# A change to a kernel

A Trainium2 kernel in raw Bass. Each change is traced through the code before it is run; then its result is given, and at the end why.

## The inputs

From the reference program:

~~~python
D_MODEL = 1024
BATCH = 1
SEQ = 512
DEPTH = 2
N_EVEN = (DEPTH + 1) // 2
N_ODD = DEPTH // 2
ALPHA = (2.0 * DEPTH) ** 0.25
BETA = (8.0 * DEPTH) ** -0.25
LN_EPS = 1e-5
NEG_INF = -1e30
D_S5 = D_MODEL // 2
S5_GROUP = 16
S5_GROUPS = D_S5 // S5_GROUP
S5_STATE = 64
DT_MIN = 0.001
DT_MAX = 0.1
D_CONV = D_MODEL // 2
CONV_WIDTH = 31
EVEN_IN = D_S5 + 2 * D_CONV
HEAD_DIM = 64
N_HEADS = D_MODEL // HEAD_DIM
N_KV_HEADS = 4
GQA = N_HEADS // N_KV_HEADS
CMP_LEN = 32
CMP_STRIDE = 16
SEL_LEN = 64
N_SELECT = 16
WINDOW = 512
Q_BLOCK = 64
FORCE_BONUS = 1e4
ROPE_THETA = 10000.0
Q_WIDTH = N_HEADS * HEAD_DIM
KV_WIDTH = N_KV_HEADS * HEAD_DIM
GATE_WIDTH = 3 * N_HEADS
ODD_IN = Q_WIDTH + 6 * KV_WIDTH + GATE_WIDTH
N_EXPERTS = 64
TOP_K = 8
D_EXPERT = D_MODEL // 4
D_SHARED = D_MODEL // 4
ROUTE_SCALE = 2.5
EXPERT_BLOCK = 128
kernel_name = "s5_conformer_nsa_moe_hybrid"
~~~

The reference program's inputs, by name, type and shape:

~~~text
x: float32 [1, 512, 1024]
ev_w_in: float32 [1, 1024, 1536]
ev_b_in: float32 [1, 1536]
s5_lam_re: float32 [1, 32, 64]
s5_lam_im: float32 [1, 32, 64]
s5_log_dt: float32 [1, 32]
s5_b_re: float32 [1, 32, 64, 16]
s5_b_im: float32 [1, 32, 64, 16]
s5_c_re: float32 [1, 32, 16, 64]
s5_c_im: float32 [1, 32, 16, 64]
s5_d: float32 [1, 32, 16]
s5_w_glu: float32 [1, 512, 512]
s5_b_glu: float32 [1, 512]
cv_w: float32 [1, 31, 512]
cv_b: float32 [1, 512]
cv_ln_g: float32 [1, 512]
cv_ln_b: float32 [1, 512]
ev_w_out: float32 [1, 1024, 1024]
od_w_in: float32 [1, 1024, 2608]
cmp_w_k: float32 [1, 32, 64, 64]
cmp_w_v: float32 [1, 32, 64, 64]
cmp_pe_k: float32 [1, 32, 64]
cmp_pe_v: float32 [1, 32, 64]
od_w_out: float32 [1, 1024, 1024]
ln1_g: float32 [2, 1024]
ln1_b: float32 [2, 1024]
ln2_g: float32 [2, 1024]
ln2_b: float32 [2, 1024]
router_w: float32 [2, 1024, 64]
router_b: float32 [2, 64]
ex_w_gate: float32 [2, 64, 1024, 256]
ex_w_up: float32 [2, 64, 1024, 256]
ex_w_down: float32 [2, 64, 256, 1024]
sh_w_gate: float32 [2, 1024, 256]
sh_w_up: float32 [2, 1024, 256]
sh_w_down: float32 [2, 256, 1024]
~~~

## The kernel

This version passes the check below. Parts that the changes do not touch are left out, as marked.

~~~python
from contextlib import ExitStack
import numpy as np
from concourse import mybir
from concourse.bass import IndirectOffsetOnAxis, ds
BF16 = mybir.dt.bfloat16
F32, F32R, U32, I32 = mybir.dt.float32, mybir.dt.float32r, mybir.dt.uint32, mybir.dt.int32
ALU, ACT, AX = mybir.AluOpType, mybir.ActivationFunctionType, mybir.AxisListType
class Names:
    pass
P = 128
SEQ, D, NT = 512, 1024, 4
KC = D // P
E, TOPK, DE = 64, 8, 256
HC = DE // P
ALPHA, EPS, ROUTE_SCALE = 4.0 ** 0.25, 1e-5, 2.5
HP = P // 2
STEPS, SLOTS = 3, 4
MIN_ROUNDS, MAX_ROUNDS = SEQ * TOPK // P // SLOTS, 31
# ... lines 19 to 21 left out
class Part:
    def __init__(self, nc, name):
        self.nc, self.name, self.stack, self.sems = nc, name, ExitStack(), []
    def __enter__(self):
        return self
    def __exit__(self, *exc):
        done = self.stack.__exit__(*exc)
        if exc[0] is None and self.sems:
            self.nc.clear_and_free_semaphores(self.sems)
            self.nc.all_engine_barrier()
        return done
    def sb(self, name, shape, dtype=F32):
        return self.stack.enter_context(self.nc.sbuf_tensor(f"{self.name}_{name}", shape, dtype))
    def ps(self, name, shape, dtype=F32):
        return self.stack.enter_context(self.nc.psum_tensor(f"{self.name}_{name}", shape, dtype))
    def sem(self, name):
        self.sems.append(self.nc.alloc_semaphore(f"{self.name}_{name}"))
        return self.sems[-1]
class Chain:
    def __init__(self, sem):
        self.sem, self.count = sem, 0
    def mark(self, instruction):
        instruction.then_inc(self.sem, 1)
        self.count += 1
        return self.count
    def link(self, engine, instruction):
        engine.wait_ge(self.sem, self.mark(instruction))
def emit_transposes(pe, x_sb, ident, banks, done, evacuated):
    for c in range(KC):
        if c >= 2:
            pe.wait_ge(evacuated[c % 2], c // 2)
        for i in range(NT):
            mm = pe.transpose(banks[c % 2][:, i * P:(i + 1) * P],
                              x_sb[:, i, :].rearrange("t (k c) -> t c k", c=KC)[:, c, :], ident)
        mm.then_inc(done, 1)
# ... lines 57 to 63 stand in the diff
        owner_id = s.sb("owner_id", [1, NBT], I32)
        last_round = s.sb("last_round", [E, 1], I32)
        per_slot = 2 * KC * DE + HC * D
        weights = s.sb("weights", [P, (SLOTS - 1) * per_slot])
        wide = g.wide[:].rearrange("p k d -> p (k d)")
        spaces = [weights[:, j * per_slot:(j + 1) * per_slot] for j in range(SLOTS - 1)] + [wide[:, 0:per_slot]]
# ... lines 70 to 88 left out
        scores, biased, rest, sel, gate, pos = [early[:, q * NT * E:(q + 1) * NT * E].rearrange("p (i e) -> p i e", i=NT) for q in range(6)]
        posT, selT, gateT = [early[0:E, 6 * NT * E + q * SEQ:6 * NT * E + (q + 1) * SEQ] for q in range(3)]
        flat_xgT = xgT[:].rearrange("p k t -> p (k t)")
        rw = flat_xgT[:, 0:KC * E].rearrange("p (c e) -> p c e", c=KC)
        gleft = flat_xgT[:, KC * E:KC * E + NT * NBT].rearrange("p (i b) -> p i b", i=NT)
        rb = s.sb("rb", [P, E])
        top = s.sb("top", [P, NT, 8])
# ... lines 96 to 103 left out
        large, small, spilt = s.sb("large", [E, NBT]), s.sb("small", [E, NBT]), s.sb("spilt", [E, NBT])
        owner, ownbase, below = s.sb("owner", [E, NBT]), s.sb("ownbase", [E, NBT]), s.sb("below", [E, NBT])
# ... lines 106 to 113 stand in the diff
        nchunk_ready, incl_done, owner_ready = s.sem("nchunk_ready"), s.sem("incl_done"), s.sem("owner_ready")
        ids_done, below_ready, rank_done = s.sem("ids_done"), s.sem("below_ready"), s.sem("rank_done")
# ... lines 116 to 131 left out
        half_done, folded, summed, stored = s.sem("half_done"), s.sem("folded"), s.sem("summed"), s.sem("stored")
        adds = Chain(s.sem("adds"))
        dve_steps = Chain(s.sem("dve_steps"))
        block = s.stack.enter_context(nc.Block())
        def load_gu(sp, e, j):
            for k, src in enumerate((w["ex_w_gate"], w["ex_w_up"])):
                sp.dma_start(wgu[j][:, k], src[layer, ds(e, 1)].rearrange("o (p c) f -> p (o c) f", c=KC)).then_inc(gu_landed[j], 16)
        def load_dn(sp, e, j):
            sp.dma_start(wdn[j][:, :, :], w["ex_w_down"][layer, ds(e, 1)].rearrange("o (p c) n -> p (o c) n", c=HC)).then_inc(dn_landed[j], 16)
        def rounds(eng):
            eng.wait_ge(owners, 2)
            last = eng.value_load(last_round[0:1, 0:1], min_val=MIN_ROUNDS - 1, max_val=MAX_ROUNDS - 1)
# ... lines 144 to 156 left out
            return k == STEPS - 1 and not (type(t) is int and t < 0)
        def later(t, k, n):
# ... lines 159 to 172 stand in the diff
                load_gu(sp, e, j)
                load_dn(sp, e, j)
# ... lines 175 to 217 left out
            if out is None:
                sp.wait_ge(summed, 1)
                g.load_wide(sp, w["od_w_in_heads"].rearrange("(p c) f -> p c f", c=KC)[:, :, 0:D])
            else:
                for i in range(NT):
                    norm.wait_tile(sp, i)
# ... lines 224 to 226 left out
        def _(pool):
# ... lines 228 to 261 left out
            for t, last in rounds(pool):
                for k in range(STEPS):
                    if not last:
                        gather_next(t, k)
# ... lines 266 to 280 stand in the diff
                for k in range(a, b):
                    mm = pe.matmul(bG[:, :], g.xT[:, k, i * P:(i + 1) * P], sgu[:, :, k, :],
                                   start=(k == 0), stop=(k == KC - 1))
                if b == KC:
                    mm.then_inc(sh_gu_done, 1)
# ... lines 286 to 354 left out
            def down(t, k):
# ... lines 356 to 366 left out
                for half in range(2):
                    cols = slice(half * 512, (half + 1) * 512)
                    for n in range(HC):
                        if not paired(t, k):
                            mm = pe.matmul(bY[half][:, :], hidT[:, n, :], wdn[j][:, n, cols], start=(n == 0), stop=(n == HC - 1))
                        else:
                            for h in range(2):
# ... lines 374 to 382 stand in the diff
                    pe.matmul(bS[:, i * E:(i + 1) * E], c["ones"], sel[:, j, :], start=False, stop=(j == i - 1))
# ... lines 384 to 394 stand in the diff
                pe.transpose(bX[0][0:E, i * P:(i + 1) * P], pos[:, i, :], c["ident"])
                mm = pe.transpose(bX[1][0:E, i * P:(i + 1) * P], gate[:, i, :], c["ident"])
            mm.then_inc(tt_done, 1)
# ... lines 398 to 404 stand in the diff
                pe.matmul(bX[0][:, i * NBT:(i + 1) * NBT], posT[:, i * P:(i + 1) * P], owner[:], start=True, stop=False)
                pe.matmul(bX[0][:, i * NBT:(i + 1) * NBT], c["negones"][0:E, :], ownbase[:], start=False, stop=True)
                mm = pe.matmul(bX[1][:, i * NBT:(i + 1) * NBT], gateT[:, i * P:(i + 1) * P], owner[:], start=True, stop=True)
            mm.then_inc(tab_done, 1)
            pe.wait_ge(below_ready, 1)
# ... lines 410 to 417 stand in the diff
            slot_list(-1, 2)
            shared_gate_up(2, 0, 4)
            slot_list(0, 0)
            shared_gate_up(2, 4, 8)
# ... lines 422 to 425 left out
            shared_gate_up(3, 0, 8)
# ... lines 427 to 449 left out
            for i in range(NT):
                if i >= 2:
                    pe.wait_ge(folded, i - 1)
                for r in range(ON_PE):
                    pe.wait_ge(landed[i][r // 2], 16)
                    for h in range(2):
                        mm = pe.matmul(bsum[i % 2][h][:, :], c["ident"], pieces[4 * i + r // 2][:, r % 2, h * 512:(h + 1) * 512],
                                       start=(r == 0), stop=(r == ON_PE - 1))
# ... lines 458 to 468 stand in the diff
                    act.wait_ge(sh_hid_ready, i)
                act.activation(sil[:], bG[:, 0:DE], ACT.Silu).then_inc(sh_silu_ready, 1)
            def shared_copy_hidden(i):
# ... lines 472 to 474 left out
                act.activation(hidT[:].rearrange("p c t -> p (c t)"), bH[:, 0:DE], ACT.Copy).then_inc(sh_hidT_ready, 1)
            def copy_rows(t, k):
                act.wait_ge(xT_done, step_no(t, k) + 1)
                act.activation(xgT[:, 0:4, :].rearrange("p k t -> p (k t)"), bX[0][:, :], ACT.Copy).then_inc(xT_a, 1)
# ... lines 479 to 484 left out
            def copy_hidden(t, k):
                act.wait_ge(hidT_done, step_no(t, k) + 1)
                act.activation(hidT[:].rearrange("p c t -> p (c t)"), bH[:, 0:DE], ACT.Copy).then_inc(hidT_ready, 1)
            def scale(t, k):
# ... lines 489 to 493 left out
                act.activation(y[k][:, 0:512], bY[0][:, :], ACT.Copy, scale=sgate[k][:, 0:1]).then_inc(y_a, 1)
            shared_silu(0)
            act.wait_ge(tab_done, 1)
            act.activation(entry[:, :, :, 6], bX[1][:, 0:NT * NBT].rearrange("p (i b) -> p i b", i=NT), ACT.Copy).then_inc(gate_hi, 1)
            act.wait_ge(rank_done, 1)
            act.activation(entry[:, :, :, 5], bL[:, 0:NT * NBT].rearrange("p (i b) -> p i b", i=NT), ACT.Copy).then_inc(tables, 1)
# ... lines 500 to 513 left out
            for t, last in rounds(act):
                for k in range(STEPS):
                    copy_hidden(t, k)
                    if not last or k + 1 < STEPS:
                        silu(*later(t, k, 1))
                    if not last or k + 2 < STEPS:
                        copy_rows(*later(t, k, 2))
                    scale(t, k)
            for i in range(NT):
# ... lines 523 to 531 stand in the diff
                    dve.wait_ge(sh_hidT_done, i)
                dve.tensor_tensor(hid[:], sil[:], bG[:, DE:2 * DE], ALU.mult).then_inc(sh_hid_ready, 1)
            def shared_sum(i):
# ... lines 535 to 537 left out
                for h in range(2):
                    cols = slice(h * 512, (h + 1) * 512)
                    last = dve.scalar_tensor_tensor(g.x[:, i, cols], g.x[:, i, cols], ALPHA, bY[h][:, :],
                                                    ALU.mult, ALU.add)
                last.then_inc(acc_ready, 1)
            def one_hot(t, k):
# ... lines 544 to 546 left out
                if not paired(t, k):
                    dve.tensor_tensor(hot[:], c["slotno"].unsqueeze(1).to_broadcast([P, NT, P]),
                                      posb[:, :, ds(slot(t, k), 1)].to_broadcast([P, NT, P]), ALU.is_equal).then_inc(hot_ready, 1)
                else:
                    for h in range(2):
                        last = dve.tensor_tensor(hot2[h][:, :, HP * h:HP * h + HP], c["slotno"][:, 0:HP].unsqueeze(1).to_broadcast([P, NT, HP]),
                                                 posb[:, :, ds(slot(t, k) + h, 1)].to_broadcast([P, NT, HP]), ALU.is_equal)
                    last.then_inc(hot_ready, 1)
            def take_list(t, k):
# ... lines 556 to 560 left out
                dve.tensor_scalar(free1[:], bL[:, 9:10], 1.0, c["negtrash"], ALU.subtract, ALU.mult).then_inc(listed_ready, 1)
                dve.wait_ge(listed_ready, b + 1)
                dve.tensor_tensor(idx[k][:], listed[k][:, 0:2], free1[:].to_broadcast([P, 2]), ALU.add).then_inc(idx_ready, 1)
# ... lines 564 to 570 left out
            def copy_rows(t, k):
                dve.wait_ge(xT_done, step_no(t, k) + 1)
                dve.tensor_copy(xgT[:, 4:8, :].rearrange("p k t -> p (k t)"), bX[1][:, :]).then_inc(xT_v, 1)
# ... lines 574 to 579 left out
            def scale(t, k):
# ... lines 581 to 584 left out
                    dve.wait_ge(scattered[k], 16 * uses(t, k))
                dve.tensor_scalar(y[k][:, 512:1024], bY[1][:, :], sgate[k][:, 0:1], None, ALU.mult).then_inc(y_v, 1)
# ... lines 587 to 601 stand in the diff
            dve.tensor_reduce(nchunk[:], over[:], AX.X, ALU.add).then_inc(nchunk_ready, 1)
            dve.tensor_tensor(pos.rearrange("p i e -> p (i e)"), bS[:, 0:NT * E],
                              sel.rearrange("p i e -> p (i e)"), ALU.mult).then_inc(pos_ready, 1)
            link(dve.tensor_tensor(gate, scores, sel, ALU.mult))
            link(dve.tensor_reduce(gsum[:], gate, AX.X, ALU.add))
            link(dve.reciprocal(ginv[:], gsum[:]))
            for i in range(NT):
                last = dve.tensor_scalar(gate[:, i, :], gate[:, i, :], ginv[:, i:i + 1], ROUTE_SCALE, ALU.mult, ALU.mult)
            last.then_inc(gate_ready, 1)
# ... lines 611 to 621 left out
            dve.wait_ge(dve_steps.sem, dve_steps.count - 1)
# ... lines 623 to 630 left out
            link(dve.tensor_tensor(small[:], small[:], spilt[:], ALU.add))
            dve.tensor_tensor(owner[:], large[:], small[:], ALU.add).then_inc(owner_ready, 1)
# ... lines 633 to 639 stand in the diff
            dve.wait_ge(tt_done, 1)
            dve.tensor_copy(posT, bX[0][0:E, :]).then_inc(tt_ready, 1)
            dve.tensor_copy(gateT, bX[1][0:E, :]).then_inc(tt_ready, 1)
            dve.tensor_scalar(selT, bX[0][0:E, :], 0.5, None, ALU.is_gt).then_inc(tt_ready, 1)
            dve.wait_ge(tab_done, 1)
            dve.tensor_copy(posb[:, :, 0:NBT], bX[0][:, 0:NT * NBT].rearrange("p (i b) -> p i b", i=NT)).then_inc(tables, 1)
            gates = bX[1][:, 0:NT * NBT].rearrange("p (i b) -> p i b", i=NT)
# ... lines 647 to 693 left out
            for i in range(NT):
                dve.wait_ge(half_done, i + 1)
                for h in range(2):
                    cols = slice(h * 512, (h + 1) * 512)
                    last = adds.mark(dve.tensor_tensor(g.x[:, i, cols], g.x[:, i, cols], bsum[i % 2][h][:, :], ALU.add))
                dve.wait_ge(adds.sem, last)
                dve.sem_inc(folded, 1)
                for r in range(ON_PE, TOPK):
                    if r < TOPK - 1:
                        adds.link(dve, add_row(i, r))
                    else:
                        add_row(i, r).then_inc(summed, 1)
                dve.wait_ge(summed, i + 1)
# ... lines 707 to 743 left out
def make_wide(nc, g):
    g.wide = nc.alloc_sbuf_tensor("wide", [P, KC, D], F32)
    g.wide_landed = nc.alloc_semaphore("wide_landed")
    loads = []
    def load_wide(sp, source):
        loads.append(source)
# ... lines 750 to 776 stand in the diff
    def dve_tile(self, dve, i):
        for h in range(2):
            last = self.steps.mark(dve.bn_stats(self.stats[:, i, h, :], self.g.x[:, i, h * 512:(h + 1) * 512]))
        dve.wait_ge(self.steps.sem, last)
        dve.bn_aggr(self.mv[:, i, :], self.stats[:, i, :, :]).then_inc(self.mv_ready, 1)
        dve.wait_ge(self.mv_ready, i + 1)
        dve.scalar_tensor_tensor(self.g.x[:, i, :], self.g.x[:, i, :], self.mv[:, i, 0:1], self.gamma[:],
# ... lines 784 to 846 stand in the diff
LC = P // GS
NCH = SEQ // LC
NPAIR = (TAPS + 1) // 2
# ... lines 850 to 854 left out
for _name, _n in (("b_in", 12), ("b_glu", 4), ("cv_b", 4), ("ln_g", 4), ("ln_b", 4), ("taps", CT * 2 * NPAIR),
# ... lines 856 to 858 left out
NCOLS = COLS["ident2"][1]
# ... lines 860 to 874 left out
def even_mixer(nc, g, w, yT):
    with Part(nc, "even") as outer:
        e = Names()
        cols = outer.sb("cols", [P, NCOLS])
        e.cols = cols
# ... lines 880 to 893 left out
def even_in_project(nc, g, w, e):
    with Part(nc, "evin") as s:
# ... lines 896 to 904 left out
        bank = [s.ps(f"bank{k}", [P, 512]) for k in range(8)]
        win_landed = [s.sem(f"win_landed{k}") for k in range(3)]
        cols_loaded, bc_loaded, cleared, bdiag_ready = s.sem("cols_loaded"), s.sem("bc_loaded"), s.sem("cleared"), s.sem("bdiag_ready")
        xt_done, xt_a, xt_v = s.sem("xt_done"), s.sem("xt_copied_act"), s.sem("xt_copied_dve")
        done, u_ready, u_stored, u_moved = s.sem("product_done"), s.sem("u_ready"), s.sem("u_stored"), s.sem("u_moved")
# ... lines 910 to 914 left out
        dve_steps = Chain(s.sem("dve_steps"))
        col = e.col
        block = s.stack.enter_context(nc.Block())
# ... lines 918 to 920 left out
        def _(sp):
# ... lines 922 to 924 left out
            sp.dma_start(e.cols[:], w["columns"]).then_inc(cols_loaded, 16)
# ... lines 926 to 941 left out
        def _(pool):
            pool.memset(e.bdiag[:], 0.0).then_inc(cleared, 1)
            for k in range(2):
                pool.memset(e.h2[k][:, :, 0:TAPS - 1], 0.0).then_inc(cleared, 1)
                pool.memset(e.h2[k][:, :, TAPS - 2 + SEQ], 0.0).then_inc(cleared, 1)
            pool.wait_ge(cleared, 5)
            pool.wait_ge(bc_loaded, 32)
            for q in range(2):
                for k in range(2):
                    pool.tensor_copy(e.bdiag[HP * q:HP * q + HP, :, k, GS * q:GS * q + GS], e.b[HP * q:HP * q + HP, k]).then_inc(bdiag_ready, 1)
# ... lines 952 to 1033 left out
        def _(dve):
# ... lines 1035 to 1126 left out
            for t in range(CT):
# ... lines 1128 to 1130 left out
                for k in range(2):
                    rows = slice(HP * k, HP * k + HP)
                    for a in range(2):
                        at = TAPS - 1 - a
                        last = dve.scalar_tensor_tensor(e.h2[k][HP * a:HP * a + HP, t, at:at + SEQ], bank[2 + n % 6][rows, :],
                                                        col["b_in"][rows, 4 + t:5 + t], sig[rows, t % 2, :], ALU.add, ALU.mult)
                last.then_inc(h_ready, 1)
def s5_and_conv(nc, g, e, yT):
    with Part(nc, "s5") as s:
# ... lines 1140 to 1148 left out
        dve_steps = Chain(s.sem("dve_steps"))
# ... lines 1150 to 1155 left out
        block = s.stack.enter_context(nc.Block())
# ... lines 1157 to 1159 left out
        def _(sp):
            sp.wait_ge(cleared, 1)
            for m in range(LC):
                at = GS * (LC - 1 - m)
                for q in range(2):
                    sp.dma_start(toep[GS * m:GS * m + GS].rearrange("p (j q) c -> p q j c", q=2)[:, q, :, at:P],
                                 e.kern[GS * q:GS * q + GS, :, 0:P - at]).then_inc(toep_ready, 16)
            for h in range(2):
                sp.wait_ge(y_copied, 2 * h + 2)
                for l in range(LC):
                    sp.dma_start(g.y_s5_dram[h * 2 * P:(h + 1) * 2 * P, l, :].rearrange("(g h) k -> h g k", h=GS),
                                 ysb[GS * l:GS * l + GS, G // 2 * h:G // 2 * (h + 1), :]).then_inc(y_stored[h], 16)
                sp.wait_ge(y_stored[h], 16 * LC)
                for t in range(2 * h, 2 * h + 2):
                    sp.dma_start(yT[:, t, :], g.y_s5_dram[t * P:(t + 1) * P].rearrange("c l k -> c (l k)")).then_inc(y_moved, 16)
            sp.wait_ge(y_moved, 64)
        @block.gpsimd
        def _(pool):
            pool.memset(toep[:], 0.0).then_inc(cleared, 1)
            pool.memset(state[:, :, :, 0], 0.0).then_inc(padded, 1)
# ... lines 1180 to 1224 left out
        def _(act):
            for b in range(4):
                h, q = b // 2, b % 2
                act.wait_ge(y_done, h + 1)
                act.activation(ysb[:, G // 2 * h:G // 2 * (h + 1), :].rearrange("p (j q) k -> p q j k", q=2)[:, q],
                               bY[b][:, :].rearrange("p (j k) -> p j k", k=NCH), ACT.Copy).then_inc(y_copied, 1)
                if b == 1:
                    act.wait_ge(conv_done, 1)
                    act.activation(yT[:, CT, :], conv_bank[0][:, :], ACT.Identity, bias=col["cv_b"][:, 0:1]).then_inc(conv_copied, 1)
            for t in range(1, CT):
                act.wait_ge(conv_done, t + 1)
                act.activation(yT[:, CT + t, :], conv_bank[t][:, :], ACT.Identity, bias=col["cv_b"][:, t:t + 1]).then_inc(conv_copied, 1)
        @block.vector
        def _(dve):
            link = lambda ins: dve_steps.link(dve, ins)
            mark = dve_steps.mark
            def diagonals(t):
                for k in range(2):
                    last = dve.tensor_tensor(diag[:, t, k], col["ident2"].unsqueeze(1).to_broadcast([P, NPAIR, HP]),
# ... lines 1244 to 1279 left out
        sq, std, rstd, eps = s.sb("sq", [P, CT, SEQ]), s.sb("std", [P, SEQ]), s.sb("rstd", [P, SEQ]), s.sb("eps", [P, 1])
        bank = [s.ps(f"bank{k}", [P, 512]) for k in range(4)]
# ... lines 1282 to 1284 left out
        mean_done, cen_ready, sq_ready, var_done, std_ready, rstd_ready, norm_ready = (
            s.sem("mean_done"), s.sem("cen_ready"), s.sem("sq_ready"), s.sem("var_done"), s.sem("std_ready"), s.sem("rstd_ready"), s.sem("norm_ready"))
        eps_ready = s.sem("eps_ready")
        col, uT = e.col, e.uT
        block = s.stack.enter_context(nc.Block())
        @block.sync
        def _(sp):
            sp.dma_start(wglu[:], w["s5_w_glu"][0].rearrange("(c p) f -> p c f", p=P)).then_inc(wglu_landed, 16)
            g.load_wide(sp, w["ev_w_out"][0].rearrange("(c p) n -> p c n", p=P))
        @block.tensor
        def _(pe):
            for k in range(CT):
                mm = pe.matmul(bM[:, :], g.c["ones"], yT[:, CT + k, :], start=(k == 0), stop=(k == CT - 1))
            mm.then_inc(mean_done, 1)
            pe.wait_ge(wglu_landed, 16)
            pe.wait_ge(gl_ready, CT)
            for f in range(CT):
                if f == 1:
                    pe.wait_ge(sq_ready, CT)
                    for k in range(CT):
                        mm = pe.matmul(bV[:, :], g.c["ones"], sq[:, k, :], start=(k == 0), stop=(k == CT - 1))
                    mm.then_inc(var_done, 1)
                for k in range(CT):
                    mm = pe.matmul(bank[f][:, :], wglu[:, k, f * P:(f + 1) * P], gl[:, k, :], start=(k == 0), stop=(k == CT - 1))
                mm.then_inc(glu_done, 1)
# ... lines 1310 to 1372 left out
def odd_in_project(nc, g, w, a):
    with Part(nc, "oddin") as s:
        win = s.sb("win", [P, KC, ODD_IN - KC_COL])
        raw, turned = s.sb("raw", [P, 2, SEQ]), s.sb("turned", [P, 2, 2, SEQ])
        bank = [s.ps(f"bank{k}", [P, 512]) for k in range(8)]
        landed = [s.sem(f"landed{k}") for k in range(2)]
        xt_done, xt_a, xt_v = s.sem("xt_done"), s.sem("xt_copied_act"), s.sem("xt_copied_dve")
        done, raw_ready, rot_done, turned_ready, roped = s.sem("product_done"), s.sem("raw_ready"), s.sem("rot_done"), s.sem("turned_ready"), s.sem("roped")
        v_done, v_ready, vc_ready = s.sem("v_done"), s.sem("v_ready"), s.sem("vc_ready")
        block = s.stack.enter_context(nc.Block())
# ... lines 1383 to 1387 left out
        def _(sp):
            src = w["od_w_in_heads"].rearrange("(p c) f -> p c f", c=KC)
            for k, (lo, hi) in enumerate(((KC_COL, KS_COL), (KS_COL, ODD_IN))):
                sp.dma_start(win[:, :, lo - KC_COL:hi - KC_COL], src[:, :, lo:hi]).then_inc(landed[k], 16)
            for k, name in enumerate(("cmp_w_k", "cmp_w_v")):
                for half in range(2):
                    sp.dma_start(a.cw[k][64 * half:64 * half + 64], w[name][0].rearrange("l d e -> d l e")).then_inc(a.cw_landed[k], 16)
            for k, name in enumerate(("kc", "vc")):
                sp.dma_start(a.kT[name][:, NP2, 0:CLEN], w["pe_columns"][:, k * CLEN:(k + 1) * CLEN]).then_inc(a.pe_landed, 16)
        @block.tensor
        def _(pe):
# ... lines 1399 to 1407 left out
            for n in range(NR):
                cols, _ = roped_tiles[n]
# ... lines 1410 to 1457 left out
        def _(dve):
            for k in range(1, KC, 2):
                dve.wait_ge(xt_done, k + 1)
                dve.tensor_copy(g.xT[:, k, :], bank[1][:, :]).then_inc(xt_v, 1)
            for n in range(NR):
                dve.wait_ge(raw_ready, n + 1)
                if n >= 2:
                    dve.wait_ge(roped, n - 1)
                dve.tensor_tensor(turned[:, n % 2, 0, :], raw[:, n % 2, :], g.c["cos"], ALU.mult)
                dve.wait_ge(rot_done, n + 1)
                dve.tensor_tensor(turned[:, n % 2, 1, :], bank[4 + n % 2][:, :], g.c["sin"], ALU.mult).then_inc(turned_ready, 1)
        @block.gpsimd
        def _(pool):
            for name in ("kc", "vc"):
                pool.memset(a.kT[name][:, NP2, CLEN:], 0.0)
            for n in range(NR):
                pool.wait_ge(turned_ready, n + 1)
                pool.tensor_tensor(roped_tiles[n][1], turned[:, n % 2, 0, :], turned[:, n % 2, 1, :], ALU.add).then_inc(roped, 1)
def compress(nc, g, w, a):
    with Part(nc, "cmp") as s:
        cw = a.cw
        shift = s.sb("shift", [P, 2])
        vT = s.sb("vT", [P, NP2, 2 * 32])
        bank = [s.ps(f"bank{k}", [P, 512]) for k in range(3)]
        done, shift_ready, ready, vt_done, v_ready = (
            s.sem("products_done"), s.sem("shift_ready"), s.sem("ready"), s.sem("vt_done"), s.sem("v_ready"))
        cleared = s.sem("cleared")
        block = s.stack.enter_context(nc.Block())
        @block.gpsimd
        def _(pool):
            pool.memset(vT[:], 0.0).then_inc(cleared, 1)
            pool.memset(a.kcmp[:, :, NCMP:], 0.0).then_inc(cleared, 1)
        @block.tensor
        def _(pe):
            for k in range(2):
                pe.wait_ge(a.cw_landed[k], 32)
            pe.wait_ge(a.pe_landed, 32)
            for n in range(CLEN):
                for k, name in enumerate(("kc", "vc")):
                    for half in range(2):
                        rows, outs = slice(64 * half, 64 * half + 64), slice(64 * (half ^ k), 64 * (half ^ k) + 64)
                        mm = pe.matmul(bank[k][outs, 0:(NP2 + 1) * NCMP], cw[k][rows, n, :],
                                       a.kT[name][rows, :, n:n + CSTRIDE * (NCMP - 1) + 1:CSTRIDE],
                                       start=(n == 0), stop=(n == CLEN - 1))
            mm.then_inc(done, 1)
            pe.wait_ge(ready, 3)
            for u in range(NP2):
                mm = pe.transpose(bank[2][0:64, u * P:(u + 1) * P], vT[:, u, :], g.c["ident"])
            mm.then_inc(vt_done, 1)
        @block.vector
        def _(dve):
            dve.wait_ge(done, 1)
            for k in range(2):
                dve.tensor_copy(shift[:, k:k + 1], bank[k][:, NP2 * NCMP:NP2 * NCMP + 1]).then_inc(shift_ready, 1)
            dve.wait_ge(shift_ready, 2)
            dve.wait_ge(cleared, 2)
            for k, rows, out in ((0, slice(0, P), a.kcmp[:, :, 0:NCMP]), (1, slice(64, P), vT[0:64, :, 0:NCMP]),
                                 (1, slice(0, 64), vT[64:P, :, 32:32 + NCMP])):
                dve.tensor_scalar(out, bank[k][rows, 0:NP2 * NCMP].rearrange("p (u n) -> p u n", u=NP2),
                                  shift[rows, k:k + 1], None, ALU.add).then_inc(ready, 1)
            dve.wait_ge(vt_done, 1)
            dve.tensor_copy(a.vcmp[:].rearrange("n u d -> n (u d)"), bank[2][0:64, 0:NP2 * P]).then_inc(v_ready, 1)
def attention(nc, g, w, a, yT):
    units = 8 * NT
    with Part(nc, "att") as s:
# ... lines 1523 to 1533 left out
        inv_ready, coef_ready, scaled = s.sem("inv_ready"), s.sem("coef_ready"), s.sem("scaled")
# ... lines 1535 to 1537 left out
        block = s.stack.enter_context(nc.Block())
# ... lines 1539 to 1561 left out
        def _(sp):
            g.load_wide(sp, w["od_w_out_heads"].rearrange("(c p) n -> p c n", p=P))
        @block.tensor
        def _(pe):
            def scores(n, out, key, done):
# ... lines 1567 to 1648 left out
        def _(act):
            copy = lambda out, in_: act.activation(out, in_, ACT.Copy)
            for k in range(units + 3):
                if k < units:
# ... lines 1653 to 1659 left out
                    for d in hosted(k):
                        act.wait_ge(c_shifted, d + 1)
                        flat = cp[d % 2][:].rearrange("p i h n -> p (i h n)")
                        act.activation(flat, flat, ACT.Exp, scale=-1.0).then_inc(c_exp, 1)
# ... lines 1664 to 1672 left out
                if k >= 6 and k % NT == 2:
# ... lines 1674 to 1676 left out
                    copy(yT[:, NU * pair + j, :], bO[d % 2][:, :]).then_inc(o_copied, 1)
        @block.vector
        def _(dve):
            def mask(n, hb):
                i, width = n % NT, (n % NT + 1) * P
                bank, half = (bSel, bWin)[hb // 2], hb % 2
                dve.tensor_tensor_reduce(prob[n % 3][:, hb, 0:width], bank[:, half, 0:width], g.c["causal"][:, (NT - 1 - i) * P:NT * P],
                                         1.0, 3e38, ALU.add, ALU.min, low[n % 2][:, hb:hb + 1]).then_inc(masked, 1)
# ... lines 1685 to 1707 left out
            def scale(n):
# ... lines 1709 to 1716 left out
                for hb in range(4):
                    dve.tensor_scalar(prob[n % 3][:, hb, 0:width], prob[n % 3][:, hb, 0:width], coef[n % 2][:, hb:hb + 1], None,
                                      ALU.mult).then_inc(scaled, 1)
# ... lines 1720 to 1742 left out
def program(nc, w, out, where):
    g = Names()
    g.h_dram = [nc.dram_tensor(f"h{layer}", (SEQ, D), F32, kind="Internal").ap() for layer in range(2)]
    g.y_dram = [nc.dram_tensor(f"y{layer}", (SEQ * TOPK, D), F32, kind="Internal").ap() for layer in range(2)]
    g.u_dram, g.y_s5_dram = (nc.dram_tensor(k, (DS5, LC, NCH), F32, kind="Internal").ap() for k in ("u_s5", "y_s5"))
    load_constants(nc, g, w["const_table"], where)
    g.x = nc.alloc_sbuf_tensor("x_sb", [P, NT, D], F32)
    g.xT = nc.alloc_sbuf_tensor("xT", [P, KC, SEQ], F32)
# ... lines 1751 to 1760 stand in the diff
def kernel(**inputs):
# ... lines 1762 to 1774 left out
~~~

## The check

Each version is built for the chip and then run in the instruction-level simulator with its race detector on. The run must end, and the outputs must be finite and agree with the reference within bounds. A version can fail by a data race, a semaphore race, a deadlock, NaN or inf, wrong values, a read of memory that it has not written, or a refusal by the build. The simulator fills memory that was never written with NaN and refuses most reads of bytes that still belong to an earlier tile.

## Change 1, to the kernel above

~~~diff
--- before.py
+++ after.py
@@ -57,7 +57,10 @@
 def moe_layer(nc, g, w, layer, out=None):
     with Part(nc, f"moe{layer}") as s:
         h_dram, y_dram = g.h_dram[layer], g.y_dram[layer]
-        norm = Norm(s, g, w["ln2_g"][layer], w["ln2_b"][layer], alone=True)
+        out_weights = g.wide_value()
+        scale_row, shift_row = s.sb("ln_g", [P, D]), s.sb("ln_b", [P, D])
+        norm1 = Norm(s, g, "ln1", w["ln1_g"][layer], w["ln1_b"][layer], scale_row, shift_row)
+        norm = Norm(s, g, "ln2", w["ln2_g"][layer], w["ln2_b"][layer], scale_row, shift_row)
         c = g.c
         posb = s.sb("posb", [P, NT, NBT + SLOTS])
         entry = s.sb("entry", [P, NT, NBT, NLIST], BF16)
@@ -106,8 +109,10 @@
         bank = [s.ps(f"bank{k}", [P, 512]) for k in range(8)]
         bX, bL, bG, bH, bY, bS = bank[0:2], bank[2], bank[3], bank[4], bank[5:7], bank[7]
         bsum = [bX, [bL, bS]]
+        bout = bank[3:7]
         ON_PE = 5
         loaded, shared_loaded, h_written = s.sem("router_loaded"), s.sem("shared_loaded"), s.sem("h_written")
+        out_done, added = s.sem("out_done"), s.sem("out_added")
         xt_done, xt_a, xt_v = s.sem("xt_done"), s.sem("xt_copied_act"), s.sem("xt_copied_dve")
         logits_done, scores_ready = s.sem("logits_done"), s.sem("scores_ready")
         sel_ready, gate_ready, pos_done, pos_ready = s.sem("sel_ready"), s.sem("gate_ready"), s.sem("pos_done"), s.sem("pos_ready")
@@ -159,14 +164,17 @@
             return t + (k + n) // STEPS, (k + n) % STEPS
         @block.sync
         def _(sp):
+            norm1.load(sp)
             sp.dma_start(rw, w["router_w"][layer].rearrange("(p c) e -> p c e", c=KC)).then_inc(loaded, 16)
             sp.dma_start(rb[:], w["router_b"][layer].partition_broadcast(P)).then_inc(loaded, 16)
             sp.dma_start(sgu[:, 0], w["sh_w_gate"][layer].rearrange("(p c) f -> p c f", c=KC)).then_inc(shared_loaded, 16)
             sp.dma_start(sgu[:, 1], w["sh_w_up"][layer].rearrange("(p c) f -> p c f", c=KC)).then_inc(shared_loaded, 16)
             sp.dma_start(sdn, w["sh_w_down"][layer].rearrange("(p c) n -> p c n", c=HC)).then_inc(shared_loaded, 16)
             for i in range(NT):
+                norm1.wait_tile(sp, i)
                 sp.dma_start(h_dram[i * P:(i + 1) * P, :], g.x[:, i, :]).then_inc(h_written, 16)
             norm.load(sp)
+            sp.wait_ge(out_done, 2 * NT)
             sp.wait_ge(owners, 2)
             for n, j in ((0, 3), (1, 0), (2, 1)):
                 e = sp.value_load(owner_id[0:1, n:n + 1], min_val=0, max_val=E - 1)
@@ -266,15 +274,31 @@
                     send(t, k)
         @block.tensor
         def _(pe):
-            emit_transposes(pe, g.x, c["ident"], bX, xt_done, (xt_a, xt_v))
-            pe.wait_ge(loaded, 32)
-            pe.wait_ge(xt_a, 4)
-            pe.wait_ge(xt_v, 4)
-            for i in range(NT):
+            def out_project(i, h):
+                n = 2 * i + h
+                if n >= 4:
+                    pe.wait_ge(added, n - 3)
+                for k in range(KC):
+                    mm = pe.matmul(bout[n % 4][:, :], g.xT[:, k, i * P:(i + 1) * P], g.wide[:, k, h * 512:(h + 1) * 512],
+                                   start=(k == 0), stop=(k == KC - 1))
+                mm.then_inc(out_done, 1)
+            def x_transposes(i):
+                norm1.wait_tile(pe, i)
+                if i:
+                    pe.wait_ge(xt_a, i)
+                    pe.wait_ge(xt_v, i)
+                for n in range(KC):
+                    mm = pe.transpose(bX[n // 4][:, (n % 4) * P:(n % 4 + 1) * P],
+                                      g.x[:, i, :].rearrange("t (k c) -> t c k", c=KC)[:, n, :], c["ident"])
+                mm.then_inc(xt_done, 1)
+            def logits(i):
+                pe.wait_ge(loaded, 32)
+                pe.wait_ge(xt_a, i + 1)
+                pe.wait_ge(xt_v, i + 1)
                 for k in range(KC):
                     mm = pe.matmul(bL[:, i * E:(i + 1) * E], g.xT[:, k, i * P:(i + 1) * P], rw[:, k, :],
                                    start=(k == 0), stop=(k == KC - 1))
-            mm.then_inc(logits_done, 1)
+                mm.then_inc(logits_done, 1)
             def shared_gate_up(i, a, b):
                 if a == 0 and i:
                     pe.wait_ge(sh_hid_ready, i)
@@ -374,9 +398,28 @@
                                 mm = pe.matmul(bY[half][HP * h:HP * h + HP, :], hidT[:, n, HP * h:HP * h + HP], wdn[2 + h][:, n, cols],
                                                start=(n == 0), stop=(n == HC - 1))
                 mm.then_inc(dn_done, 1)
+            pe.wait_ge(g.wide_landed, out_weights)
+            out_project(0, 0)
+            out_project(0, 1)
+            out_project(1, 0)
+            x_transposes(0)
+            out_project(1, 1)
+            logits(0)
+            out_project(2, 0)
+            x_transposes(1)
+            out_project(2, 1)
+            logits(1)
+            out_project(3, 0)
+            x_transposes(2)
+            out_project(3, 1)
+            logits(2)
             pe.wait_ge(shared_loaded, 48)
+            pe.wait_ge(added, 2 * NT - 3)
             shared_gate_up(0, 0, 4)
-            pe.wait_ge(sel_ready, 1)
+            x_transposes(3)
+            logits(3)
+            shared_gate_up(0, 4, 8)
+            pe.wait_ge(sel_ready, 2)
             for i in range(NT):
                 pe.matmul(bS[:, i * E:(i + 1) * E], c["upto"], sel[:, i, :], start=True, stop=(i == 0))
                 for j in range(i):
@@ -384,11 +427,11 @@
             for i in range(NT):
                 mm = pe.matmul(bS[0:E, 256:257], sel[:, i, :], c["ones"][:, 0:1], start=(i == 0), stop=(i == NT - 1))
             mm.then_inc(pos_done, 1)
-            shared_gate_up(0, 4, 6)
+            shared_gate_up(1, 0, 2)
             pe.wait_ge(nchunk_ready, 1)
             pe.matmul(bH[0:E, 260:262], c["upto"][0:E, 0:E], nchunk[:], start=True, stop=True)
             pe.matmul(bH[0:E, 264:266], c["ones"][0:E, 0:E], nchunk[:], start=True, stop=True).then_inc(incl_done, 1)
-            shared_gate_up(0, 6, 8)
+            shared_gate_up(1, 2, 4)
             pe.wait_ge(pos_ready, 1)
             pe.wait_ge(gate_ready, 1)
             for i in range(NT):
@@ -398,7 +441,7 @@
             pe.wait_ge(owner_ready, 1)
             pe.matmul(bS[0:1, 300:300 + NBT], c["rowno"][0:E, 0:1], owner[:], start=True, stop=True)
             pe.matmul(bS[0:E, 0:NBT], c["upto"][0:E, 0:E], owner[:], start=True, stop=True).then_inc(ids_done, 1)
-            shared_gate_up(1, 0, 4)
+            shared_gate_up(1, 4, 8)
             pe.wait_ge(owner_ready, 2)
             pe.wait_ge(tt_ready, 3)
             for i in range(NT):
@@ -410,8 +453,8 @@
             for i in range(NT):
                 mm = pe.matmul(bL[:, i * NBT:(i + 1) * NBT], selT[:, i * P:(i + 1) * P], below[:], start=True, stop=True)
             mm.then_inc(rank_done, 1)
-            shared_gate_up(1, 4, 8)
             shared_transposes(0)
+            pe.wait_ge(added, 2 * NT)
             shared_down(0)
             shared_transposes(1)
             pe.wait_ge(tables, TABLES)
@@ -458,11 +501,20 @@
                 mm.then_inc(half_done, 1)
         @block.scalar
         def _(act):
-            for k in range(0, KC, 2):
-                act.wait_ge(xt_done, k + 1)
-                act.activation(g.xT[:, k, :], bX[0][:, :], ACT.Copy).then_inc(xt_a, 1)
-            act.wait_ge(logits_done, 1)
-            act.activation(scores.rearrange("p i e -> p (i e)"), bL[:, 0:NT * E], ACT.Sigmoid).then_inc(scores_ready, 1)
+            def copy_x(i):
+                act.wait_ge(xt_done, i + 1)
+                act.activation(g.xT[:, 0:4, i * P:(i + 1) * P], bX[0][:, :].rearrange("p (k t) -> p k t", k=4), ACT.Copy).then_inc(xt_a, 1)
+            norm1.act_tile(act, 0)
+            copy_x(0)
+            norm1.act_tile(act, 1)
+            copy_x(1)
+            norm1.act_tile(act, 2)
+            copy_x(2)
+            norm1.act_tile(act, 3)
+            copy_x(3)
+            for a, b in ((0, NT - 1), (NT - 1, NT)):
+                act.wait_ge(logits_done, b)
+                act.activation(scores[:, a:b, :].rearrange("p i e -> p (i e)"), bL[:, a * E:b * E], ACT.Sigmoid).then_inc(scores_ready, 1)
             def shared_silu(i):
                 act.wait_ge(sh_gu_done, i + 1)
                 if i:
@@ -523,9 +575,23 @@
                 norm.act_tile(act, i)
         @block.vector
         def _(dve):
-            for k in range(1, KC, 2):
-                dve.wait_ge(xt_done, k + 1)
-                dve.tensor_copy(g.xT[:, k, :], bX[1][:, :]).then_inc(xt_v, 1)
+            def add_out(i, h):
+                n, cols = 2 * i + h, slice(h * 512, (h + 1) * 512)
+                dve.wait_ge(out_done, n + 1)
+                dve.scalar_tensor_tensor(g.x[:, i, cols], g.x[:, i, cols], ALPHA, bout[n % 4][:, :],
+                                         ALU.mult, ALU.add).then_inc(added, 1)
+            def copy_x(i):
+                dve.wait_ge(xt_done, i + 1)
+                dve.tensor_copy(g.xT[:, 4:8, i * P:(i + 1) * P], bX[1][:, :].rearrange("p (k t) -> p k t", k=4)).then_inc(xt_v, 1)
+            norm1.dve_begin(dve)
+            for i in range(NT):
+                add_out(i, 0)
+                if i:
+                    copy_x(i - 1)
+                add_out(i, 1)
+                dve.wait_ge(added, 2 * i + 2)
+                norm1.dve_tile(dve, i)
+            copy_x(NT - 1)
             def shared_hidden(i):
                 dve.wait_ge(sh_silu_ready, i + 1)
                 if i:
@@ -587,15 +653,18 @@
             link = lambda ins: dve_steps.link(dve, ins)
             mark = dve_steps.mark
             dve.wait_ge(loaded, 32)
-            dve.wait_ge(scores_ready, 1)
-            link(dve.tensor_tensor(biased, scores, rb[:].unsqueeze(1).to_broadcast([P, NT, E]), ALU.add))
-            for i in range(NT):
-                last = mark(dve.max(top[:, i, :], biased[:, i, :]))
-            dve.wait_ge(dve_steps.sem, last)
-            for i in range(NT):
-                last = mark(dve.match_replace(rest[:, i, :], top[:, i, :], biased[:, i, :], -3e38))
-            dve.wait_ge(dve_steps.sem, last)
-            dve.tensor_tensor(sel, rest, biased, ALU.not_equal).then_inc(sel_ready, 1)
+            for a, b in ((0, NT - 1), (NT - 1, NT)):
+                dve.wait_ge(scores_ready, 1 if a == 0 else 2)
+                link(dve.tensor_tensor(biased[:, a:b, :], scores[:, a:b, :], rb[:].unsqueeze(1).to_broadcast([P, b - a, E]), ALU.add))
+                for i in range(a, b):
+                    last = mark(dve.max(top[:, i, :], biased[:, i, :]))
+                dve.wait_ge(dve_steps.sem, last)
+                for i in range(a, b):
+                    last = mark(dve.match_replace(rest[:, i, :], top[:, i, :], biased[:, i, :], -3e38))
+                dve.wait_ge(dve_steps.sem, last)
+                dve.tensor_tensor(sel[:, a:b, :], rest[:, a:b, :], biased[:, a:b, :], ALU.not_equal).then_inc(sel_ready, 1)
+            shared_hidden(0)
+            dve.wait_ge(sel_ready, 2)
             dve.wait_ge(pos_done, 1)
             link(dve.tensor_copy(cnt[:], bS[0:E, 256:257]))
             link(dve.tensor_scalar(over[:].rearrange("e v k -> e (v k)"), c["thresholds"][0:E, :], cnt[:, 0:1], None, ALU.is_lt))
@@ -633,7 +702,6 @@
             link(dve.tensor_scalar(ownbase[:], c["aslot"][0:E, :], excl[:, 0:1], float(P), ALU.subtract, ALU.mult))
             link(dve.tensor_tensor(ownbase[:], ownbase[:], large[:], ALU.mult))
             dve.scalar_tensor_tensor(ownbase[:], small[:], small_base[:, 0:1], ownbase[:], ALU.mult, ALU.add).then_inc(owner_ready, 1)
-            shared_hidden(0)
             dve.wait_ge(ids_done, 1)
             dve.tensor_copy(owner_id[0:1, :], bS[0:1, 300:300 + NBT]).then_inc(owners, 1)
             dve.tensor_copy(below[:], bS[0:E, 0:NBT]).then_inc(below_ready, 1)
@@ -750,27 +818,24 @@
         sp.dma_start(g.wide[:], source).then_inc(g.wide_landed, 16)
     def wait_wide(pe):
         pe.wait_ge(g.wide_landed, 16 * len(loads))
-    g.load_wide, g.wait_wide = load_wide, wait_wide
+    def wide_value():
+        return 16 * len(loads)
+    g.load_wide, g.wait_wide, g.wide_value = load_wide, wait_wide, wide_value
 class Norm:
-    def __init__(self, s, g, gamma, beta, alone=False):
-        self.g, self.alone = g, alone
-        self.gamma, self.beta = s.sb("ln_g", [P, D]), s.sb("ln_b", [P, D])
+    def __init__(self, s, g, tag, gamma, beta, scale, shift):
+        self.g, self.gamma, self.beta = g, scale, shift
         self.gamma_dram, self.beta_dram = gamma, beta
-        self.stats, self.mv = s.sb("ln_stats", [P, NT, 2, 6]), s.sb("ln_mv", [P, NT, 2])
-        self.std, self.rstd, self.eps = s.sb("ln_std", [P, NT]), s.sb("ln_rstd", [P, NT]), s.sb("ln_eps", [P, 1])
-        self.loaded, self.eps_ready = s.sem("ln_loaded"), s.sem("ln_eps_ready")
-        self.mv_ready, self.std_ready, self.rstd_ready = s.sem("ln_mv_ready"), s.sem("ln_std_ready"), s.sem("ln_rstd_ready")
-        self.centred, self.scaled = s.sem("ln_centred"), s.sem("ln_scaled")
-        self.done, self.last_done = s.sem("ln_done"), s.sem("ln_last_done")
-        self.steps = Chain(s.sem("ln_dve_steps"))
+        self.stats, self.mv = s.sb(f"{tag}_stats", [P, NT, 2, 6]), s.sb(f"{tag}_mv", [P, NT, 2])
+        self.std, self.rstd, self.eps = s.sb(f"{tag}_std", [P, NT]), s.sb(f"{tag}_rstd", [P, NT]), s.sb(f"{tag}_eps", [P, 1])
+        self.loaded, self.eps_ready = s.sem(f"{tag}_loaded"), s.sem(f"{tag}_eps_ready")
+        self.mv_ready, self.std_ready, self.rstd_ready = s.sem(f"{tag}_mv_ready"), s.sem(f"{tag}_std_ready"), s.sem(f"{tag}_rstd_ready")
+        self.centred, self.done = s.sem(f"{tag}_centred"), s.sem(f"{tag}_done")
+        self.steps = Chain(s.sem(f"{tag}_dve_steps"))
     def load(self, sp):
         sp.dma_start(self.gamma[:], self.gamma_dram.partition_broadcast(P)).then_inc(self.loaded, 16)
         sp.dma_start(self.beta[:], self.beta_dram.partition_broadcast(P)).then_inc(self.loaded, 16)
     def wait_tile(self, engine, i):
-        if i < NT - 1:
-            engine.wait_ge(self.done, i + 1)
-        else:
-            engine.wait_ge(self.last_done, 1)
+        engine.wait_ge(self.done, i + 1)
     def dve_begin(self, dve):
         dve.memset(self.eps[:], EPS).then_inc(self.eps_ready, 1)
         dve.wait_ge(self.loaded, 32)
@@ -784,63 +849,14 @@
                                  ALU.subtract, ALU.mult).then_inc(self.centred, 1)
         dve.wait_ge(self.std_ready, i + 1)
         dve.reciprocal(self.rstd[:, i:i + 1], self.std[:, i:i + 1]).then_inc(self.rstd_ready, 1)
-        if self.alone or i == NT - 1:
-            dve.wait_ge(self.centred, i + 1)
-            dve.wait_ge(self.rstd_ready, i + 1)
-            dve.scalar_tensor_tensor(self.g.x[:, i, :], self.g.x[:, i, :], self.rstd[:, i:i + 1], self.beta[:],
-                                     ALU.mult, ALU.add).then_inc(self.done if i < NT - 1 else self.last_done, 1)
+        dve.wait_ge(self.centred, i + 1)
+        dve.wait_ge(self.rstd_ready, i + 1)
+        dve.scalar_tensor_tensor(self.g.x[:, i, :], self.g.x[:, i, :], self.rstd[:, i:i + 1], self.beta[:],
+                                 ALU.mult, ALU.add).then_inc(self.done, 1)
     def act_tile(self, act, i):
         act.wait_ge(self.eps_ready, 1)
         act.wait_ge(self.mv_ready, i + 1)
         act.activation(self.std[:, i:i + 1], self.mv[:, i, 1:2], ACT.Sqrt, bias=self.eps[:, 0:1]).then_inc(self.std_ready, 1)
-        if i < NT - 1 and not self.alone:
-            act.wait_ge(self.centred, i + 1)
-            act.wait_ge(self.rstd_ready, i + 1)
-            act.activation(self.g.x[:, i, :], self.g.x[:, i, :], ACT.Copy, scale=self.rstd[:, i:i + 1]).then_inc(self.scaled, 1)
-    def pool_tile(self, pool, i):
-        if i < NT - 1:
-            pool.wait_ge(self.loaded, 32)
-            pool.wait_ge(self.scaled, i + 1)
-            pool.tensor_tensor(self.g.x[:, i, :], self.g.x[:, i, :], self.beta[:], ALU.add).then_inc(self.done, 1)
-def out_project_norm(nc, name, g, yT, gamma, beta):
-    with Part(nc, name) as s:
-        norm = Norm(s, g, gamma, beta)
-        bank = [s.ps(f"bank{k}", [P, 512]) for k in range(4)]
-        done, summed = s.sem("product_done"), s.sem("summed")
-        block = s.stack.enter_context(nc.Block())
-        @block.sync
-        def _(sp):
-            norm.load(sp)
-        @block.tensor
-        def _(pe):
-            g.wait_wide(pe)
-            for n in range(2 * NT):
-                i, h = n // 2, n % 2
-                if n >= 4:
-                    pe.wait_ge(summed, n - 3)
-                for k in range(KC):
-                    mm = pe.matmul(bank[n % 4][:, :], yT[:, k, i * P:(i + 1) * P], g.wide[:, k, h * 512:(h + 1) * 512],
-                                   start=(k == 0), stop=(k == KC - 1))
-                mm.then_inc(done, 1)
-        @block.vector
-        def _(dve):
-            norm.dve_begin(dve)
-            for i in range(NT):
-                for h in range(2):
-                    n, cols = 2 * i + h, slice(h * 512, (h + 1) * 512)
-                    dve.wait_ge(done, n + 1)
-                    dve.scalar_tensor_tensor(g.x[:, i, cols], g.x[:, i, cols], ALPHA, bank[n % 4][:, :],
-                                             ALU.mult, ALU.add).then_inc(summed, 1)
-                dve.wait_ge(summed, 2 * i + 2)
-                norm.dve_tile(dve, i)
-        @block.scalar
-        def _(act):
-            for i in range(NT):
-                norm.act_tile(act, i)
-        @block.gpsimd
-        def _(pool):
-            for i in range(NT):
-                norm.pool_tile(pool, i)
 DS5, G, GS, NS = 512, 32, 16, 64
 TAPS, CT = 31, 4
 NJ = G * NS // P
@@ -1751,10 +1767,8 @@
     make_wide(nc, g)
     g.ident_loaded, g.consts_loaded, g.x_loaded = (nc.alloc_semaphore(k) for k in ("ident_loaded", "consts_loaded", "x_loaded"))
     even_mixer(nc, g, w, g.xT)
-    out_project_norm(nc, "out0", g, g.xT, w["ln1_g"][0], w["ln1_b"][0])
     moe_layer(nc, g, w, 0)
     odd_mixer(nc, g, w, g.xT)
-    out_project_norm(nc, "out1", g, g.xT, w["ln1_g"][1], w["ln1_b"][1])
     moe_layer(nc, g, w, 1, out[0])
 AS_THEY_ARE = ["x", "ev_w_in", "s5_w_glu", "ev_w_out", "cmp_w_k", "cmp_w_v", "ln1_g", "ln1_b", "ln2_g", "ln2_b", "router_w",
                "router_b", "ex_w_gate", "ex_w_up", "ex_w_down", "sh_w_gate", "sh_w_up", "sh_w_down"]
~~~

### Trace

1. The diff, hunk by hunk.
- `moe_layer` head: `out_weights`, shared `scale_row`/`shift_row`, `norm1` and `norm`.
- Banks: `bout = bank[3:7]`, the same banks as `bG`, `bH`, `bY[0]`, `bY[1]`. New semaphores `out_done`, `added`.
- SP: `norm1.load`, per-tile wait before the `h_dram` store, `out_done` wait before expert loads.
- PE: `out_project`, `x_transposes`, `logits`, and a new interleave with `shared_gate_up`. `logits_done` now counts 4.
- ACT: `norm1.act_tile`, `copy_x`, and sigmoid in two pieces.
- DVE: `add_out`, `copy_x`, `norm1.dve_tile`, selection in two pieces, `shared_hidden(0)` moved earlier.
- `Norm`: a tag, shared rows, one `done`; the ACT and Pool halves go. `out_project_norm` goes, with its calls.

2. Are the shared rows overwritten too soon? `norm.load(sp)` follows `norm1.wait_tile(sp, i)` for i = 0..3, so `done` is 4. The last DVE reader of `beta` makes that increment and the `gamma` reads precede it. The rows are free by then.

3. Does `out_weights` name the right load? It is taken before this layer's SP body appends another load. In layer 0 `loads` holds the `ev_w_out` entry, so the value is 16. In layer 1 the entries are `ev_w_out`, `od_w_in_heads` and `od_w_out_heads`, so the value is 48. Later wide writes sit behind `sp.wait_ge(out_done, 2 * NT)`, 8 finished products. The placement of `sgu` and `sdn` is in left-out lines. Their sizes, 4096 and 2048 columns, fill one slot of 6144, and the first expert loads use slots 3, 0 and 1. Nothing printed puts them in `g.wide`.

4. Is `g.xT` overwritten while `out_project` still reads it? `copy_x(i)` writes only columns `i * P:(i + 1) * P` after `xt_done` i+1. `x_transposes(i)` waits for `done` i+1, which follows `added` 2i+2, which needs both products of tile i. For tile 0 those are products 0 and 1; for tile 3, products 6 and 7. Closed.

5. PSUM reuse in `bout`. n=4 waits `added >= 1`, n=5 waits 2, n=6 waits 3 and n=7 waits 4, so each previous user of its bank was consumed. `shared_gate_up(0, 0, 4)` writes `bG` = bank 3, last used by n=4. The wait `added >= 5` covers that fifth add. Bank 4 is next used by the `bH` count products, after `nchunk_ready`, which DVE issues after all eight adds. `shared_down(0)` has `added >= 8` for banks 5 and 6.

6. Can the interleave deadlock? PE issues products 0, 1, 2, then `x_transposes(0)`. DVE needs only products 0 and 1 for tile 0, and ACT supplies the square root. Middle trip: PE issues product 4 (added 1), transposes 1 (done 2), then product 5. DVE has add 3, tile 1, add 4, `copy_x(1)`, then add 5. Product 5 does not depend on add 5, and `logits(1)` needs `xt_v` 2, which comes earlier on DVE. Last trip: products 6 and 7 are issued before `logits(2)`, so DVE finishes tile 3 and then runs `copy_x(3)`, while `x_transposes(3)` waits only for `done` 4. No cycle.

7. Does moving `shared_hidden(0)` close a cycle? PE finishes `shared_gate_up(0, 4, 8)` before waiting `sel_ready` 2. ACT runs both sigmoids, then `shared_silu(0)`. DVE makes both selections, then `shared_hidden(0)`. `shared_gate_up(1, 0, 2)` waits `sh_hid_ready` 1, which DVE gives before its `pos_done` wait. Progress continues.

8. `bX`: `x_transposes(i)` waits `xt_a` and `xt_v` to i, and ACT reads bank 0 while DVE reads bank 1. The later pos/gate transposes follow `pos_ready`, issued after the final copies. No two engines are loose on those banks.

9. `bL`, bank 2: who touches it around the split sigmoid? PE writes `bL[:, i * E:(i + 1) * E]` for each tile. ACT's first piece is `act.wait_ge(logits_done, 3)` and reads `bL[:, 0:192]` on all 128 partitions. PE's `logits(3)` writes columns 192 to 255 on the same partitions. Columns are disjoint, but the four tiles use 1 KiB of one 2 KiB bank.

10. Does any wait separate these two? Before `logits(3)` PE waits `loaded` 32, `xt_a >= 4` and `xt_v >= 4`. ACT raises `xt_a` to 4 in `copy_x(3)`, and its next instruction is the first sigmoid. `xt_v` 4 is DVE's `copy_x(3)`, which knows nothing of that sigmoid. `scores_ready` 1 is awaited by DVE only, and after `copy_x(3)`. PE's next wait tied to it is `sel_ready` 2, after `logits(3)`. In the other direction, ACT's first piece needs only `logits(0..2)`. Neither side is ordered with the other.

11. Is overlap real? `logits_done` reached 3 before `x_transposes(3)` was issued, so ACT does not stall there. When the tile-3 copies end, no further wait holds ACT before the sigmoid or PE before eight matmuls into the same bank. The Trainium skill's PSUM page says that a TensorE write and a ScalarE read in one bank and quadrant at once raise `PSUM_COLLISION` even at disjoint columns, and calls for guarding by bank × quadrant. All four quadrants are shared. Before the change a single `logits_done` after all four tiles kept ACT out of the bank.

12. Second sigmoid: it waits `logits_done` 4, and PE then works in `bG` and `bS`. `start=True` in `logits(3)` clears bits, not the data of columns 0 to 191. `scores`, `biased`, `rest` and `sel` are split on tiles 0:3 and 3:4, each step behind its chain wait. Every `done` increment now comes from DVE alone, so the semaphore waits are unambiguous.

13. Space: the new per-partition tiles are a second set of statistics, 192 + 32 + 16 + 16 + 4 bytes before padding, so growth is small. ACT, DVE and PE operands are fp32 in legal memories.

14. Weighing: slot reuse, `g.xT`, `bout` and the queue interleave all close. What stays open is bank 2, read by ACT's first sigmoid while PE writes `logits(3)` with nothing between them, at nearly the same moment. The forecast is a PSUM bank conflict reported as a data race; the doubt left is whether disjoint columns in a bank are flagged.

Verdict before the run: it fails with a data race (chance of passing: 27 in 100).

### Result

The version failed with a data race.

~~~text
PsumBankConflict: PSUM bank conflict (core 0): PE WRITE(moe0_bank2) and the earlier Activation READ(moe0_bank2) both use PSUM bank 2, partitions 0-31, and nothing orders them: the earlier instruction is Activation instruction #64 and engine PE is only synchronized with Activation instructions through #63.
Prior Instruction I-2829 : ACT Activation wait:S[moe0_logits_done]>=3 out=[dt.float32@moe0_xy_set+3072:[[6144, 128], [1, 192]]] in=[dt.float32@moe0_bank2_set:[[512, 128], [1, 192]], 0, 1, 0] func=ActivationFunctionType.Sigmoid  update:S[moe0_scores_ready]++1
Current Instruction I-1963 :  PE Matmult wait:S[moe0_xt_copied_dve]>=4 out=[dt.float32@moe0_bank2_set+192:[[512, 128], [1, 64]]] in=[dt.float32@moe0_xgT_set:[[1024, 128], [1, 64]], dt.float32@xT_set+384:[[4096, 128], [1, 128]]] start_tensor_calc=True stop_tensor_calc=False tile_size=(128, 128) tile_position=(0, 0) 
~~~

## Trying a fix

Steps 9 to 11 found this fault. The message's PE write to `moe0_bank2` at +192, 64 columns, is `logits(3)`; Activation instruction #64 reads 192 columns there. PE knows only #63, `copy_x(3)`. A wait on `scores_ready` before `logits(3)` supplies the missing order and keeps the split selection.

~~~diff
--- before.py
+++ after.py
@@ -293,4 +293,6 @@
                 mm.then_inc(xt_done, 1)
             def logits(i):
+                if i == NT - 1:
+                    pe.wait_ge(scores_ready, 1)
                 pe.wait_ge(loaded, 32)
                 pe.wait_ge(xt_a, i + 1)
~~~

PE now writes tile 3 only after the first sigmoid has left bank 2. That sigmoid needs `logits_done` 3 and `copy_x(3)`, both fed by PE work placed before the new wait, so no cycle forms. The second `scores_ready` increment follows `logits_done` 4 and so comes after the wait. No space or count changes. The doubt left is a second fault in the moved shared work or in left-out lines, which the first stop hid. Chance of passing: 80 in 100.

The patched version passed the check.

The run confirms that the added wait closes the conflict in both layers, which share this code, and that no deadlock follows; the patched version was not run on a chip. It cures the fault and gives up the overlap of the first sigmoid with `logits(3)` and with the PE work queued behind it. The split selection stays. Calling `logits(3)` after `shared_gate_up(0, 4, 8)`, with the same wait, would order the pair too; that was not tried.

## Why change 1 failed

The rule that decides is bank × quadrant, whatever the columns; both the message and the Trainium skill's PSUM page give it. By that page an overlap on the chip raises `PSUM_COLLISION` and the reads mostly return wrong data. Before the change one `logits_done` increment followed all four tiles, so ACT read the bank only after PE's last logits write. Chip: not run.

The trace in hindsight. The forecast was right, and steps 9 to 11 decided it. The result settles step 14's doubt, since disjoint columns are flagged. Step 3 rested on left-out lines for where `sgu` and `sdn` lie. Step 6 is false in that `x_transposes(3)` "waits only for `done` 4": it also waits for `xt_a` 3 and `xt_v` 3, as step 8 says. Both come from copies that ACT issues before `norm1.act_tile(act, 3)` and DVE issues after add 6 and before add 7, and product 6 stands before `x_transposes(3)` on PE, so no cycle follows.

To carry over. When a PSUM read that waited for a whole bank's products is split to start earlier, check that the products still to come go to another bank or quadrant, or wait for that read; disjoint columns do not separate them.
